# A change to a kernel

A Trainium2 kernel in raw Bass. Each change is traced through the code before it is run; then its result is given, and at the end why.

## The inputs

From the reference program:

~~~python
D_MODEL = 1024
BATCH = 1
SEQ = 2048
DEPTH = 2
RET_HEADS = 4
RET_QK_DIM = 64
RET_V_DIM = 128
RET_CHUNK = 128
MLA_HEADS = 4
MLA_Q_RANK = 384
MLA_KV_RANK = 256
MLA_NOPE_DIM = 128
MLA_ROPE_DIM = 64
MLA_V_DIM = 128
ATTN_BLOCK = 128
ROPE_DIM = 64
ROPE_BASE = 10000.0
CONV_WIDTH = D_MODEL
CONV_KERNEL = 31
EPS = 1e-6
RET_WIDTH = RET_HEADS * RET_V_DIM
MLA_WIDTH = MLA_HEADS * MLA_V_DIM
MIX_WIDTH = RET_WIDTH + MLA_WIDTH
EV_SPLITS = (RET_HEADS * RET_QK_DIM, RET_HEADS * RET_QK_DIM, RET_WIDTH, RET_WIDTH,
             MLA_Q_RANK, MLA_KV_RANK, MLA_ROPE_DIM, MLA_WIDTH)
EV_IN_WIDTH = 2 * RET_HEADS * RET_QK_DIM + 2 * RET_WIDTH + MLA_Q_RANK + MLA_KV_RANK + MLA_ROPE_DIM + MLA_WIDTH
OD_IN_WIDTH = 3 * CONV_WIDTH
N_EVEN = (DEPTH + 1) // 2
N_ODD = DEPTH // 2
kernel_name = 'hybrid_retention_mla_conformer_encoder'
~~~

The reference program's inputs, by name, type and shape:

~~~text
x: float32 [1, 2048, 1024]
c: float32 [1, 1024]
positions: int32 [1, 2048]
ada_w: float32 [2, 1024, 3072]
ada_b: float32 [2, 3072]
pre_g: float32 [2, 1024]
post_g: float32 [2, 1024]
ev_w_in: float32 [1, 1024, 2752]
ev_dec_f: float32 [1, 4]
ev_dec_b: float32 [1, 4]
ev_q_norm_g: float32 [1, 384]
ev_w_uq: float32 [1, 384, 768]
ev_kv_norm_g: float32 [1, 256]
ev_w_ukv: float32 [1, 256, 1024]
ev_w_out: float32 [1, 1024, 1024]
od_w_in: float32 [1, 1024, 3072]
od_b_in: float32 [1, 3072]
od_dw_w: float32 [1, 31, 1024]
od_dw_b: float32 [1, 1024]
od_ln_g: float32 [1, 1024]
od_ln_b: float32 [1, 1024]
od_w_out: float32 [1, 1024, 1024]
~~~

## The kernel

This version passes the check below. Parts that the changes do not touch are left out, as marked.

~~~python
import math
from contextlib import ExitStack
import concourse.bass as bass
from concourse import mybir
F32 = mybir.dt.float32
F32R = mybir.dt.float32r
I32 = mybir.dt.int32
ALU = mybir.AluOpType
ACT = mybir.ActivationFunctionType
AX = mybir.AxisListType
P = 128
D = 1024
S = 2048
NT = S // P
KD = D // P
# ... lines 16 to 19 left out
NOPE, ROPE = 128, 64
# ... lines 21 to 23 left out
RET_COLS = 2 * H * DK + 2 * H * DV
MLA_COLS = QR + KVR + ROPE + H * DV
SCALE = float(NOPE + ROPE) ** -0.5
BANK = 512
C_ID, C_ONE, C_FWD, C_BWD, C_IDX, C_FREQ = 0, P, 2 * P, 3 * P, 4 * P, 4 * P + 4
C_END = C_FREQ + HALF
K_C, K_ADAB, K_PRE, K_LNG, K_LNB = 0, KD, 7 * KD, 9 * KD, 10 * KD
K_ODD, O_DWB, O_BIN, O_END = 11 * KD, TAPS, TAPS + 1, TAPS + 4
K_QG = K_ODD + KD * O_END
K_KVG = K_QG + QR // P
# ... lines 34 to 42 left out
def lined_up(at):
    return at + (RESIDUE - at) % LINE
class Room:
    def __init__(self, nc, *spans):
        self.nc = nc
        self.spans = [list(x) for x in spans]
    def take(self, name, shape, dt=F32):
        size = 4 * math.prod(shape[1:])
        for span in self.spans:
            at = lined_up(span[0]) if size >= LINE else (span[0] + 31) // 32 * 32
            if at + size <= span[1]:
                span[0] = at + size
                return self.nc.alloc_sbuf_tensor_at(name, shape, dt, offset=at)
        raise ValueError(f"no room for {name}: {self.spans}")
# ... lines 57 to 60 left out
def counters(nc, ctx):
    taken = []
    def end():
        nc.clear_and_free_semaphores(taken)
        nc.all_engine_barrier()
    def sem(name):
        taken.append(nc.alloc_semaphore(name=name))
        return taken[-1]
    ctx.callback(end)
    return sem
def open_store(nc, ctx, early):
    st = Store()
    def sb(name, shape, dt=F32):
        return ctx.enter_context(nc.sbuf_tensor(name, shape, dt))
    def sb_early(name, shape, dt=F32):
        return early.enter_context(nc.sbuf_tensor(name, shape, dt))
    st.const = sb("const", [P, C_FWD])
    st.cols = sb("cols", [P, K_END])
    st.silu_c = sb("silu_c", [P, KD])
    st.gain = sb("gain", [P, 2, KD])
    st.shift = sb("shift", [P, 2, KD])
    st.gate = [sb("gate0", [P, D])]
    st.q_w = sb("q_w", [P, H, 2])
    st.k_w = sb("k_w", [P, H, 2])
    st.c_w = sb("c_w", [P, 2, H])
    st.held = ctx.enter_context(nc.semaphore("held"))
    st.neg_half = sb("neg_half", [P, 8])
    st.tail = sb("tail", [P, 8])
    st.lg = sb("lg", [P, 2 * H])
    st.early_at = nc.sbuf_base
    st.cos = sb_early("cos", [P, NT, HALF])
    st.sin = sb_early("sin", [P, NT, HALF])
    st.table = sb_early("table", [P, C_END - C_FWD])
    st.decay = sb_early("decay", [P, H, P])
# ... lines 95 to 97 left out
    st.h_t = dram("h_t", [NT, P, D])
    st.ret_pack = dram("ret_pack", [NT, P, RP_END])
    st.mix = dram("mix", [S, D])
    st.q_t = dram("q_t", [H, P, S])
    st.k_t = dram("k_t", [H, P, S])
    st.qr_t = dram("qr_t", [H, ROPE, S])
    st.v = dram("v", [S, H * DV])
    st.mla_gate = dram("mla_gate", [S, H * DV])
    st.x1 = dram("x1", [S, D])
    st.conv = dram("conv", [KD, P, S])
    st.odd_gate = dram("odd_gate", [KD, P, S])
    return st
def setup(nc, st, const, cols, row, positions, turning, ada_w, layer, w, w_hi, w_lo, w_raw, w_in, xt, x_pieces, xn, ps_h, spare):
    with ExitStack() as ctx:
# ... lines 112 to 118 stand in the diff
        ang, turns_i, turns, red, bit = turning
        low = sb("low", [P, 2 * H])
# ... lines 121 to 127 left out
        ada = sb("ada", [P, NW, 2 * D])
# ... lines 129 to 131 left out
        sq = xn[:]
        ssq, ms, rstd = [[sb(f"{n}_x{i}", [P, 1]) for i in range(2)] for n in ("ssq", "ms", "rstd")]
# ... lines 134 to 137 left out
        x_ahead = [sem(f"x_ahead{i}") for i in range(2)]
        ada_in = [sem(f"ada_in{i}") for i in range(NW)]
# ... lines 140 to 153 left out
        sq_done = sem("sq_done")
        ms_done = sem("ms_done")
        rstd_done = sem("rstd_done")
        xn_done = sem("xn_done0")
        x0_turned = sem("x0_turned")
        w0_in = [sem(f"w0_in{k}") for k in range(KD // 2)]
# ... lines 160 to 164 left out
        def place(k):
            return k if k < NW else k - NW + NPE
        @block.sync
        def _(sp):
# ... lines 169 to 173 left out
            sp.dma_start(xt[:, 0, :], x_pieces[0]).then_inc(x_ahead[0], 16)
            def load_w(j, k, arrived):
# ... lines 176 to 187 stand in the diff
        @block.scalar
        def _(act):
# ... lines 190 to 192 left out
            act.activation(tiny[:, 1, :], tiny[:, 0, :], ACT.Exp, scale=-1.0).then_inc(a_step, 1)
            act.wait_ge(x_ahead[0], 16)
            act.activation(sq, xt[:, 0, :], ACT.Square, accum_out=ssq[0][:]).then_inc(sq_done, 1)
            act.wait_ge(rstd_done, 1)
            act.activation(xn[:], xt[:, 0, :], ACT.Copy, scale=rstd[0][:]).then_inc(xn_done, 1)
            act.wait_ge(e_ready, 1)
# ... lines 199 to 216 stand in the diff
            def norm(i):
                pool.wait_ge(sq_done, i + 1)
                pool.tensor_scalar(ms[i][:], ssq[i][:], 1.0 / D, EPS, ALU.mult, ALU.add).then_inc(ms_done, 1)
                pool.wait_ge(ms_done, i + 2)
                pool.tensor_tensor(rstd[i][:], ms[i][:], st.neg_half[:, 0:1], ALU.pow).then_inc(rstd_done, 1)
            norm(0)
# ... lines 223 to 233 left out
            for i, c in enumerate((-0.0019350051879882812, -3.0199159819e-07)):
                pool.wait_ge(red_step, 2 + i)
# ... lines 236 to 241 stand in the diff
            pool.wait_ge(bit_ready, 4)
# ... lines 243 to 249 stand in the diff
            pe.matmul(dec_ps[:, 0:2 * H], ones[0:1, :], dec_row[:],
                      start=True, stop=True).then_inc(dec_done, 1)
            pe.wait_ge(xn_done, 1)
            for k in range(KD):
                mm = pe.transpose(ps_h[k // 4][:, (k % 4) * P:(k % 4 + 1) * P], xn[:, k * P:(k + 1) * P], ident)
            mm.then_inc(x0_turned, 1)
            pe.wait_ge(c_ready, 1)
            for k in range(NPE):
                pe.wait_ge(ada_in[k], 16)
                for m in range(2 * KD):
                    mm = pe.matmul(mod_ps[:, m * NPE + k:m * NPE + k + 1], ada[:, k, m * P:(m + 1) * P], st.silu_c[:, k:k + 1],
                                   start=True, stop=True)
            mm.then_inc(mod_first, 1)
            pe.wait_ge(mod_sum, KD - NPE)
# ... lines 264 to 268 left out
        def _(dve):
# ... lines 270 to 313 left out
            for k in range(NPE, KD):
                dve.wait_ge(ada_in[place(k)], 16 if k < NW else 32)
                if k == NPE:
                    ins = dve.tensor_scalar(acc_ps[:], ada[:, k, :], st.silu_c[:, k:k + 1], None, ALU.mult)
                else:
                    dve.wait_ge(mod_sum, k - NPE)
                    ins = dve.scalar_tensor_tensor(acc if k == KD - 1 else acc_ps[:], ada[:, place(k), :],
# ... lines 321 to 330 stand in the diff
                dve.wait_ge(mod_turned, m + 1)
                ins = dve.tensor_reduce(mods[:, 4 * m:4 * m + 4], acc_ps[:, m * BANK:(m + 1) * BANK].rearrange("p (a b) -> p a b", b=P),
# ... lines 333 to 335 left out
            b0 = K_ADAB + layer * 3 * KD
            dve.tensor_tensor(st.shift[:, layer, :], mods[:, 0:KD], st.cols[:, b0:b0 + KD], ALU.add)
# ... lines 338 to 343 stand in the diff
            return ctx.enter_context(nc.sbuf_tensor(name, shape, dt))
        sem = counters(nc, ctx)
        ssq = sb("ssq", [P, 2])
        ms = sb("ms", [P, 2])
        rstd = sb("rstd", [P, 2])
# ... lines 349 to 356 left out
        def bank(name):
            return ctx.enter_context(nc.psum_tensor(name, [P, BANK], F32))
# ... lines 359 to 439 left out
            def norm(t, s, pair):
                if not (isinstance(t, int) and t < 2):
                    act.wait_ge(x_in[s], 16 * pair)
                act.activation(xn[:], xt[:, s, :], ACT.Square, accum_out=ssq[:, s:s + 1]).then_inc(ss_ready, 1)
                act.wait_ge(rstd_ready, t + 1)
                act.wait_ge(h_turned, t)
                act.activation(xn[:], xt[:, s, :], ACT.Copy, scale=rstd[:, s:s + 1]).then_inc(xn_ready, 1)
# ... lines 447 to 682 left out
def project_mla(nc, st, w_in, w_uq, w_ukv, first_raw, h_hi, h_lo, pack, in_raw, kr_keep, early, k_in, q_in, begun):
    with ExitStack() as ctx:
        def sb(name, shape, dt=F32):
            return ctx.enter_context(nc.sbuf_tensor(name, shape, dt))
        sem = counters(nc, ctx)
# ... lines 688 to 706 left out
        ssq = sb("ssq2", [P, 2])
        ms = sb("ms2", [P, 2])
        rstd = sb("rstd2", [P, 2])
        cn = sb("cn", [P, QR + KVR])
        kr = sb("kr", [P, 2, HALF])
        ct_hi, ct_lo, kn, qn, turned = in_raw
# ... lines 713 to 717 left out
        def bank(name):
            return ctx.enter_context(nc.psum_tensor(name, [P, BANK], F32))
# ... lines 720 to 771 left out
        turned_stored, rows_stored = begun.turned_stored, begun.rows_stored
        ident = st.const[:, C_ID:C_ID + P]
        tail_view = w_in.rearrange("(k a p) n -> k p a n", p=P, a=2)
        uq_view = w_uq.rearrange("(k p) n -> p k n", p=P)
        ukv_view = w_ukv.rearrange("(k p) n -> p k n", p=P)
        row_tiles = {n: a.rearrange("(n p) d -> n p d", p=P) for n, a in
                     (("mix", st.mix), ("v", st.v), ("mg", st.mla_gate))}
# ... lines 779 to 784 stand in the diff
                tile(t, t % 2, t // 2)
            with eng.Fori(1, NT // 2 - 1) as j:
# ... lines 787 to 790 left out
        def _(sp):
# ... lines 792 to 798 left out
            def store_turned(t, s):
                hold(sp, st, tq_out, t + 1)
                hold(sp, st, tk_out, 2 * t + 2)
                for view, b, n in ((k_view, 4, 4), (q_view, 0, 4), (qr_view, 8, 2)):
                    src = turned[s][:, b * P:(b + n) * P]
                    sp.dma_start(view[t], src.rearrange("p (b t) -> p b t", b=n)).then_inc(turned_stored[s], 16)
            def first_group():
                sp.wait_ge(mix_ready, NT - 1)
                sp.wait_ge(fwd_done, NT - 1)
                for s in range(2):
                    sp.wait_ge(turned_stored[s], 48 * 6)
                (q, qr, *ks) = early
# ... lines 811 to 815 left out
            def tile(t, s, pair):
# ... lines 817 to 821 left out
                if not (isinstance(t, int) and t == 0):
                    store_turned(t - 1, 1 - s)
                for name, src, ready in (("mg", mg, mg_out), ("mix", mixr, mix_ready), ("v", v_sb, v_out)):
                    hold(sp, st, ready, t + 1)
                    dst = row_tiles[name][t]
                    sp.dma_start(dst[:, 0:H * DV], src[:]).then_inc(rows_stored, 16)
            for k in range(KD // 2):
                sp.dma_start(wi_raw[:, 2 * k:2 * k + 2, LORA:], tail_view[k][:, :, RET_COLS + LORA:RET_COLS + MLA_COLS])\
                  .then_inc(tail_in[k], 16)
# ... lines 831 to 837 stand in the diff
            def split_h(t, s):
                act.wait_ge(ht_in, 16 * (t - 1))
                act.wait_ge(mg_done, t)
                act.activation(h_hi[s][:], ht[:], ACT.Copy).then_inc(hi_ready, 1)
            def turns_out(t, s, pair):
                act.wait_ge(tk_done, t + 1)
                act.wait_ge(turned_stored[s], 48 * pair)
                act.activation(turned[s][:, 4 * P:8 * P], ps_tk[:], ACT.Copy).then_inc(tk_out, 1)
                act.wait_ge(tr_done, t + 1)
                act.activation(turned[s][:, 8 * P:10 * P], ps_tr[:, 0:2 * P], ACT.Copy)
                act.activation(kr_keep[s * ROPE:(s + 1) * ROPE, bass.ds(pair * P, P)], ps_tr[0:ROPE, 2 * P:3 * P], ACT.Copy)\
                   .then_inc(tk_out, 1)
            def tile(t, s, pair):
                act.wait_ge(cq_done, t + 1)
                act.activation(cn[:, 0:QR], ps_cq[:, 0:QR], ACT.Square, accum_out=ssq[:, 0:1]).then_inc(ss_ready, 1)
                act.wait_ge(ckv_done, t + 1)
                act.wait_ge(ss_ready, 2 * t + 1)
                act.activation(cn[:, QR:], ps_ckv[:, 0:KVR], ACT.Square, accum_out=ssq[:, 1:2]).then_inc(ss_ready, 1)
# ... lines 856 to 858 left out
                act.activation(cn[:, 0:QR], ps_cq[:, 0:QR], ACT.Copy, scale=rstd[:, 0:1])
                act.activation(kr[:].rearrange("p a f -> p (a f)"), ps_ckv[:, KVR:KVR + ROPE], ACT.Copy)
                act.activation(cn[:, QR:], ps_ckv[:, 0:KVR], ACT.Copy, scale=rstd[:, 1:2]).then_inc(cn_ready, 1)
# ... lines 862 to 874 left out
                ends = isinstance(t, int) and t == NT - 1
# ... lines 876 to 888 left out
            def split_up():
                act.wait_ge(ukv_in, 16)
                for k in range(KVR // P):
                    act.activation(ukv_hi[:, k, :], ukv_raw[:, k, :], ACT.Copy,
                                   scale=st.cols[:, K_KVG + k:K_KVG + k + 1]).then_inc(up_hi, 1)
                act.wait_ge(uq_in, 16)
                for k in range(QR // P):
                    act.activation(uq_hi[:, k, :], uq_raw[:, k, :], ACT.Copy,
                                   scale=st.cols[:, K_QG + k:K_QG + k + 1]).then_inc(up_hi, 1)
# ... lines 898 to 907 left out
        def _(pool):
            def tile(t, s, pair):
                hold(pool, st, ss_ready, 2 * t + 2)
                pool.tensor_scalar(ms[:, 0:1], ssq[:, 0:1], 1.0 / QR, EPS, ALU.mult, ALU.add)
                pool.tensor_scalar(ms[:, 1:2], ssq[:, 1:2], 1.0 / KVR, EPS, ALU.mult, ALU.add).then_inc(ms_ready, 1)
                hold(pool, st, ms_ready, t + 1)
                pool.tensor_tensor(rstd[:], ms[:], st.neg_half[:, 0:2], ALU.pow).then_inc(rstd_ready, 1)
# ... lines 915 to 918 left out
                ends = isinstance(t, int) and t == NT - 1
                if ends:
                    pool.wait_ge(mg_done, NT)
# ... lines 922 to 934 stand in the diff
                pool.wait_ge(tail_hi, k + 1)
                pool.tensor_tensor(wi_lo[:, *at], wi_raw[:, *at], wi_hi[:, *at].bitcast(F32), ALU.subtract).then_inc(mg_lo, 1)
            over_tiles(pool, tile)
        @block.vector
        def _(dve):
            def split_h(t, s):
                hold(dve, st, hi_ready, t + 1)
                dve.tensor_tensor(h_lo[s][:], ht[:], h_hi[s][:].bitcast(F32), ALU.subtract).then_inc(lo_ready, 1)
            def tile(t, s, pair):
# ... lines 944 to 979 left out
                ends = isinstance(t, int) and t == NT - 1
# ... lines 981 to 1135 left out
        src = kr_keep[a * ROPE:(a + 1) * ROPE, 2 * q * P:2 * (q + 1) * P].rearrange("p (n t) -> p n t", t=P)
# ... lines 1137 to 1140 left out
        src = kr_keep[a * ROPE:(a + 1) * ROPE, 2 * q * P:2 * (q + 1) * P].rearrange("p (n t) -> p n t", t=P)
        dve.wait_ge(begun.kr_hi, 4 * q + 2 * a + 2)
        high = kr_rows(tensor, rows, q, a).bitcast(F32)
# ... lines 1144 to 1148 left out
def k_low(pool, begun, k_st, q):
    c = slice(q * BANK, (q + 1) * BANK)
    pool.wait_ge(begun.khi_done, q + 1)
    pool.tensor_tensor(begun.k_lo[:, c], k_st[:], begun.k_hi[:, c].bitcast(F32), ALU.subtract).then_inc(begun.klo_done, 1)
# ... lines 1153 to 1168 left out
        return nc.alloc_sbuf_tensor_at(name, [P, n], F32R, offset=offset)
    def sem(name):
        return ctx.enter_context(nc.semaphore(name))
# ... lines 1172 to 1176 left out
        sem(n) for n in ("khi_done", "klo_done", "kr_hi", "kr_ready", "rot_hi", "rot_ready", "qhi_done", "qlo_first")]
    f.turned_stored = [sem(f"turned_stored{i}") for i in range(2)]
    f.rows_stored = sem("rows_stored")
    return f
def attention(nc, st, ada_w, acc, kr_keep, early_at, early, k_in, q_in, begun, w_out, w_raw, w_lo, mix, mix_in, xt, x, x_in, out_stored):
    with ExitStack() as ctx:
        def sb(name, shape, dt=F32):
            return ctx.enter_context(nc.sbuf_tensor(name, shape, dt))
        sem = counters(nc, ctx)
# ... lines 1186 to 1200 left out
        w_hi = nc.alloc_sbuf_tensor_at("wo_hi", [P, KD, D], F32R, offset=w_hi_at)
# ... lines 1202 to 1221 left out
        def bank(name):
            return ctx.enter_context(nc.psum_tensor(name, [P, BANK], F32))
# ... lines 1224 to 1253 left out
        k_view = st.k_t.rearrange("h p (q t) -> h q p t", t=BANK)
        v_view = st.v.rearrange("(q b p) (h d) -> h q p b d", p=P, b=QB, d=DV)
        q_view = st.q_t.rearrange("h p (g t) -> h g p t", t=GQ)
        qr_view = st.qr_t.rearrange("h r (g t) -> h g r t", t=GQ)
# ... lines 1258 to 1291 left out
        def first(n):
# ... lines 1293 to 1298 left out
        def _(sp):
            def load_k(m4, q):
                sp.dma_start(k_st[q][:], k_view[m4 // QB][q]).then_inc(k_in[q], 16)
            def load_v(m4, q):
                sp.dma_start(v_st[q][:], v_view[m4 // QB][q]).then_inc(v_in[q], 16)
            def load_q(m):
                sp.dma_start(q_st[:], q_view[m // QB][m % QB]).then_inc(q_in, 16)
                sp.dma_start(qr_st[0:ROPE, :], qr_view[m // QB][m % QB]).then_inc(q_in, 16)
                sp.dma_start(qr_st[ROPE:P, :], qr_view[m // QB][m % QB]).then_inc(q_in, 16)
            def group(n, s, score, values, write):
                if isinstance(n, int) and n == NG:
                    sp.wait_ge(s_done, 16 * NG)
                    for (k, c), arrived in zip(pieces[:KD], wo_in[:KD]):
                        sp.dma_start(w_raw[:, k, c], w_out[k * P:(k + 1) * P, c]).then_inc(arrived, 16)
                for b in range(QB):
# ... lines 1314 to 1337 left out
                    if isinstance(n, int) and n == NG and b == 1:
                        for (k, c), arrived in zip(pieces[KD:], wo_in[KD:]):
                            sp.dma_start(w_raw[:, k, c], w_out[k * P:(k + 1) * P, c]).then_inc(arrived, 16)
                        sp.wait_ge(q_ready, NG)
                        sp.wait_ge(rot_ready, NG)
                        sp.wait_ge(klo_done, 4 * NG)
                        sp.wait_ge(out_stored, 16 * (NG - 3))
# ... lines 1345 to 1350 stand in the diff
            sp.wait_ge(begun.rows_stored, 48 * NT)
            for q in range(QB):
# ... lines 1353 to 1356 left out
        def _(act):
# ... lines 1358 to 1360 left out
            def exps(n, s, b, kb):
# ... lines 1362 to 1366 left out
                act.activation(probs[s][b][:, kb * BANK:(kb + 1) * BANK], bank_of(n, b, kb), ACT.Exp, bias=bias[b % 2][:],
                               scale=SCALE, accum_out=sums[s][:, b, kb:kb + 1]).then_inc(exp_done, 1)
# ... lines 1369 to 1373 left out
            def w_piece(n, b, i):
                for j in w_steps(n, b)[i:i + 1]:
# ... lines 1376 to 1381 left out
                    act.activation(w_hi[:, k, c], w_raw[:, k, c], ACT.Copy).then_inc(wohi_done, 1)
            def group(n, s, score, values, write):
                for b in range(QB):
                    turned = turned_in(n, b, values, write)
# ... lines 1386 to 1521 left out
        def _(pe):
# ... lines 1523 to 1562 left out
            def group(n, s, score, values, write):
                for b in range(QB):
                    turned = turned_in(n, b, values, write)
# ... lines 1566 to 1596 left out
        return w_hi, w_hi_at
def even_out(nc, st, x, acc, h_all, w_hi, w_lo, low, high, ps_a, ps_b, xn, xt1, wp, wp_src, mix, mix_in, xt0, x_in, out_stored):
    with ExitStack() as ctx:
        def sb(name, shape, dt=F32):
            return ctx.enter_context(nc.sbuf_tensor(name, shape, dt))
        sem = counters(nc, ctx)
        xt = [xt0, xt1]
        m_hi = [low.take(f"m_hi{i}", [P, D], F32R) for i in range(2)]
        m_lo0 = low.take("m_lo0", [P, D], F32R)
        ssy, msy, ry, ssx, msx, rx = small = [st.tail[:, i:i + 1] for i in range(6)]
        sq = high.take("sq_e", [P, D])[:]
        post_at = lined_up(high.spans[0][0])
        post = nc.alloc_sbuf_tensor_at("post", [P, D], F32, offset=post_at)
        m_lo = [m_lo0, high.take("m_lo1", [P, D], F32R)]
        scale1 = high.take("scale_e", [P, KD])
        mods = high.take("mods_e", [P, 2 * KD])
        x1 = [acc[:, i * D:(i + 1) * D] for i in range(2)]
        ps_y = [ps_a[:, 0:D], ps_b[:, 0:D]]
        ps_m = ps_a[:, D:2 * D]
        ps_x = ps_b[:, D:2 * D]
        wp_raw, wp_hi, wp_lo = wp
        row_in = sem("row_in")
# ... lines 1619 to 1627 left out
        mhi_done = sem("mhi_done")
        mlo_done = sem("mlo_done")
# ... lines 1630 to 1688 left out
        def _(act):
            def split_mix(t, s):
                act.wait_ge(m_turned, t + 1)
                if not (isinstance(t, int) and t < 2):
                    act.wait_ge(y_done, t - 1)
                act.activation(m_hi[s][:], ps_m[:], ACT.Copy).then_inc(mhi_done, 1)
            def next_norm(t, s):
                act.wait_ge(x1_done, t + 1)
                act.activation(sq, x1[s], ACT.Square, accum_out=ssx).then_inc(ssx_done, 1)
                act.wait_ge(rx_done, t + 1)
                act.wait_ge(x_turned, t)
                act.activation(xn[:], x1[s], ACT.Copy, scale=rx).then_inc(xn_done, 1)
            def turned_out(t):
                act.wait_ge(x_turned, t + 1)
                for k in range(KD):
                    ins = act.activation(h_all[:, k, bass.ds(t * P, P)], ps_x[:, k * P:(k + 1) * P], ACT.Identity,
                                         scale=st.gain[:, 1, k:k + 1], bias=st.shift[:, 1, k:k + 1])
                ins.then_inc(h_done, 1)
            def tile(t, s, pair, first, ahead):
# ... lines 1708 to 1713 left out
                if ahead:
                    act.wait_ge(y_done, t + 1)
                    act.activation(sq, ps_y[s][:], ACT.Square, accum_out=ssy).then_inc(ssy_done, 1)
# ... lines 1717 to 1726 left out
        def _(pool):
            def rstd(ss, ms, r, n, before, mid, done):
# ... lines 1729 to 1732 left out
            def tile(t, s, pair, first, ahead):
                if not first:
                    rstd(ssx, msx, rx, t, ssx_done, msx_done, rx_done)
# ... lines 1736 to 1739 left out
                rstd(ssy, msy, ry, t + 1, ssy_done, msy_done, ry_done)
                hold(pool, st, yn_done, t + 1)
                hold(pool, st, x_in[s], 16 * pair + 16)
                pool.tensor_tensor(x1[s], x1[s], xt[s][:], ALU.add).then_inc(x1_done, 1)
            over_tiles(pool, tile)
        @block.vector
        def _(dve):
            def split_mix(t, s):
# ... lines 1748 to 1757 stand in the diff
                    dve.tensor_tensor(st.gate[1][:], ps_x, st.gate[1][:], ALU.mult).then_inc(gate_ready, 1)
                hold(dve, st, ry_done, t + 1)
                hold(dve, st, x1_stored[s], 16 * pair)
                if not first:
# ... lines 1762 to 1768 left out
            split_mix(0, 0)
            reduce_mods(0)
# ... lines 1771 to 1776 stand in the diff
            reduce_mods(1)
            b0 = K_ADAB + 3 * KD
# ... lines 1779 to 1787 left out
        def _(pe):
# ... lines 1789 to 1802 left out
            def tile(t, s, pair, first, ahead):
# ... lines 1804 to 1824 left out
                if first:
# ... lines 1826 to 1838 left out
                mm.then_inc(gate_done, 1)
            turn_mix(0, 0, 0)
# ... lines 1841 to 1851 stand in the diff
        G_TAPS = 11
        V_TAPS = TAPS - G_TAPS
# ... lines 1854 to 1864 left out
        SLOTS = [(i, tb) for i in range(2) for tb in range(2)] + [(i, tb) for tb in range(2, TB) for i in range(2)]
        SLOTS += whole(B, 1) + whole(A, 1)
        for c, before in ((2, whole(G, 0)[0:3]), (3, whole(G, 0)[3:4]), (4, whole(G, 1)), (5, whole(G, 2)[0:3]),
                          (6, whole(G, 2)[3:4]), (7, whole(G, 3))):
# ... lines 1869 to 1872 left out
        NSLOT = len(SLOTS)
        HALF_READ = NSLOT - 6
# ... lines 1875 to 1881 stand in the diff
        for i in range(1, 3):
            at = lined_up(low.spans[0][0])
            wp_lo.append(low.take(f"wp_lo{i}", [P, KD, P], F32R))
            wp_raw.append(nc.alloc_sbuf_tensor_at(f"wp_raw{i}", [P, KD, P], F32, offset=at))
            wp_hi.append(low.take(f"wp_hi{i}", [P, KD, P], F32R))
        product = [low.take(f"product{h}", [P, HS]) for h in range(2)]
        u = [high.take("u0", [P, S + 2 * PAD])]
        conv_g = high.take("conv_g", [P, S])
        conv_o = [low.take("conv_o0", [P, HS])[:], high.take("conv_o1", [P, HS])[:]]
        u.append(high.take("u1", [P, S + 2 * PAD]))
        gate = [st.gate[0][:, i * BANK:(i + 1) * BANK] for i in range(2)]
        ps = [ps_a[:, n * BANK:(n + 1) * BANK] for n in range(NB)]
        acc = [ps_b[:, h * HS:(h + 1) * HS] for h in range(2)]
        ssy, msy, ry, ssx, msx, rx = tail["small"]
        y15, x15, xt15, xn15, ps_x15 = tail["y"], tail["x1"], tail["xt"], tail["xn"], tail["ps_x"]
# ... lines 1897 to 1908 left out
        added = sem("added")
        conv_done = sem("conv_done")
# ... lines 1911 to 1917 stand in the diff
        x_added = sem("x_added")
        x_squared = sem("x_squared")
# ... lines 1920 to 1924 left out
        w_view = w_in.rearrange("(k p) (a c m) -> a c p k m", p=P, a=3, m=P)
# ... lines 1926 to 1960 left out
        def _(sp):
            def load_w(i):
                m, c = PARTS[i]
                sp.dma_start(wp_raw[places[i]][:], w_view[SRC[m]][c]).then_inc(wp_in[places[i]], 16)
# ... lines 1965 to 2046 left out
        def _(act):
# ... lines 2048 to 2069 left out
            def gated(s, c, tb):
# ... lines 2071 to 2076 left out
                act.dma_start(st.odd_gate[c][:, tb * BANK:(tb + 1) * BANK], gate[n % 2]).then_inc(gate_stored[n % 2], 16)
            def next_w(ks):
                for k in ks:
                    act.wait_ge(next_in[k], 16)
                    act.activation(w_hi[:, k, :], w_raw[:, k, :], ACT.Copy).then_inc(o.whi_done, 1)
            def high(tb, ks):
                c = slice(tb * BANK, (tb + 1) * BANK)
                for k in ks:
                    act.activation(h_hi[:, k, c], h_all[:, k, c], ACT.Copy).then_inc(hhi_done, 1)
            def turned_out(t):
                for k in range(KD):
                    ins = act.activation(h_all[:, k, t * P:(t + 1) * P], ps_x15[:, k * P:(k + 1) * P], ACT.Identity,
                                         scale=st.gain[:, 1, k:k + 1], bias=st.shift[:, 1, k:k + 1])
                ins.then_inc(h_ready, 1)
            high(0, range(0, 3))
            act.activation(product[0][:], y15, ACT.Square, accum_out=ssy).then_inc(y_squared, 1)
# ... lines 2093 to 2097 left out
            act.activation(product[1][:], x15, ACT.Square, accum_out=ssx).then_inc(x_squared, 1)
            sigmoid(0, 0, 0)
            act.wait_ge(x_rstd, 2)
            act.activation(xn15[:], x15, ACT.Copy, scale=rx).then_inc(x_normed, 1)
# ... lines 2102 to 2106 left out
            high(3, range(KD))
            split_w(2)
            act.wait_ge(pads_done, 4)
            for s, (i, tb) in enumerate(SLOTS):
# ... lines 2111 to 2119 left out
                if s == NSLOT - 5:
                    next_w(range(0, 3))
                if s == NSLOT - 4:
# ... lines 2123 to 2125 left out
                if s == TURN_N - 1:
                    act.wait_ge(o.n_turned, 1)
                    for k in range(KD):
# ... lines 2129 to 2136 stand in the diff
                s = slot_of(PARTS.index((A, c)), tb)
                dve.wait_ge(z_done, s + 1)
# ... lines 2139 to 2180 left out
            def norm(t):
                dve.wait_ge(o.rv_done, t + 1)
                if t == 0:
                    dve.wait_ge(conv_stored[0], 16 * KD)
                dve.wait_ge(o.n_turned, t)
                dve.tensor_scalar(o.nt[:], o.ps_v, o.mv[:, 0:1], o.rv[:, 1:2], ALU.subtract, ALU.mult).then_inc(o.n_done, 1)
# ... lines 2187 to 2263 left out
def odd_tiles(nc, ctx, st, room, soon, ps_b, out):
    o = Store()
    def at(name, offset, shape=(P, KD, P), dt=F32):
        return nc.alloc_sbuf_tensor_at(name, list(shape), dt, offset=offset)
    def sem(name):
        return ctx.enter_context(nc.semaphore(name))
# ... lines 2270 to 2274 left out
    o.m_hi = [at("mo_hi0", soon.u1, dt=F32R), room.take("mo_hi1", [P, KD, P], F32R)]
    o.m_lo = [at("mo_lo0", soon.u1 + 4 * D, dt=F32R), room.take("mo_lo1", [P, KD, P], F32R)]
    o.xt = [at("x_o0", soon.conv_o1, (P, D)), room.take("x_o1", [P, D])]
    o.yn = room.take("yn_o", [P, D])
    o.res = [room.take(f"res{i}", [P, D]) for i in range(2)]
    small = Room(nc, (soon.small, soon.small + 512))
    o.stats = small.take("stats_o", [P, 2, 6])
    o.mv = small.take("mv_o", [P, 2])
    o.rv = small.take("rv_o", [P, 2])
    o.ssy, o.msy, o.ry = [small.take(f"{n}_o", [P, 1]) for n in ("ssy", "msy", "ry")]
    o.ps_v, o.ps_n = ps_b[:, 0:D], ps_b[:, D:2 * D]
    o.whi_done = sem("wzhi_done")
    o.wlo_done = sem("wzlo_done")
# ... lines 2288 to 2293 stand in the diff
    o.var_done = sem("var_done")
    o.rv_done = sem("rv_done")
# ... lines 2296 to 2299 left out
    o.mhi_done = sem("mohi_done")
    o.mlo_done = sem("molo_done")
# ... lines 2302 to 2306 left out
def odd_out(nc, st, w_hi, w_lo, o, ps_a):
    with ExitStack() as ctx:
        sem = counters(nc, ctx)
        vt, gt, xt, nt, act_t, m_t, m_hi, m_lo, yn, res = o.vt, o.gt, o.xt, o.nt, o.act_t, o.m_t, o.m_hi, o.m_lo, o.yn, o.res
# ... lines 2311 to 2313 left out
        n_done, n_turned, act_done, m_done, mhi_done, mlo_done = o.n_done, o.n_turned, o.act_done, o.m_done, o.mhi_done, o.mlo_done
# ... lines 2315 to 2335 left out
        def _(sp):
# ... lines 2337 to 2344 left out
            def load_x(t, s):
                sp.dma_start(xt[s][:], x1_tiles[t]).then_inc(x_in[s], 16)
            def tile(t, s, pair, ahead):
                if ahead >= 4:
                    load_v(t + 4, s)
                if ahead >= 2:
                    load_g(t + 2, s)
                hold(sp, st, res_done, t + 1)
                sp.dma_start(out_tiles[t], res[s][:]).then_inc(res_stored[s], 16)
# ... lines 2354 to 2359 stand in the diff
        @block.scalar
        def _(act):
            def activate(t):
# ... lines 2363 to 2366 left out
                for k in range(KD):
                    ins = act.activation(act_t[:, k, :], ps_n[:, k * P:(k + 1) * P], ACT.Silu,
                                         scale=st.cols[:, K_LNG + k:K_LNG + k + 1], bias=st.cols[:, K_LNB + k:K_LNB + k + 1])
# ... lines 2370 to 2375 left out
            def tile(t, s, pair, ahead):
                if ahead >= 1:
# ... lines 2378 to 2381 left out
                act.activation(act_t[:].rearrange("p k t -> p (k t)"), ps_y[s], ACT.Square, accum_out=ssy[:]).then_inc(ssy_done, 1)
            over_tiles(act, tile)
        @block.gpsimd
        def _(pool):
# ... lines 2386 to 2395 left out
            def tile(t, s, pair, ahead):
# ... lines 2397 to 2407 left out
                pool.tensor_tensor(res[s][:], yn[:], xt[s][:], ALU.add).then_inc(res_done, 1)
            over_tiles(pool, tile)
        @block.vector
        def _(dve):
            def norm(t):
                hold(dve, st, v_turned, t + 1)
                for n in range(2):
                    ins = dve.bn_stats(stats[:, n, :], ps_v[:, n * BANK:(n + 1) * BANK])
                ins.then_inc(stats_done, 1)
                hold(dve, st, stats_done, t + 1)
                dve.bn_aggr(mv[:], stats[:].rearrange("p a b -> p (a b)")).then_inc(mv_done, 1)
                hold(dve, st, rv_done, t + 1)
                hold(dve, st, n_turned, t)
                dve.tensor_scalar(nt[:], ps_v, mv[:, 0:1], rv[:, 1:2], ALU.subtract, ALU.mult).then_inc(n_done, 1)
# ... lines 2422 to 2500 left out
def hybrid_trunk(nc, consts, columns, rows, positions, x, ada_w, ev_w_in, ev_w_uq, ev_w_ukv, ev_w_out,
                 od_w_in, od_w_out, out):
    with ExitStack() as ctx:
        early = ExitStack()
        st = open_store(nc, ctx, early)
        st.rows = rows
        shared, weights, raws = ExitStack(), ExitStack(), ExitStack()
        shared.enter_context(nc.sbuf_tensor("to_line", [P, (lined_up(nc.sbuf_base) - nc.sbuf_base) // 4], F32))
        spare = nc.alloc_sbuf_tensor_at("mod_sums", [P, 2 * D], F32, offset=nc.sbuf_base)
        h_hi = [shared.enter_context(nc.sbuf_tensor(f"h_hi{i}", [P, KD, P], F32R)) for i in range(2)]
        h_lo = [shared.enter_context(nc.sbuf_tensor(f"h_lo{i}", [P, KD, P], F32R)) for i in range(2)]
# ... lines 2512 to 2515 left out
        w_hi = weights.enter_context(nc.sbuf_tensor("w1_hi", [P, KD, RET_COLS], F32R))
        w1_at = (nc.sbuf_base + 31) // 32 * 32
        w_lo = weights.enter_context(nc.sbuf_tensor("w1_lo", [P, KD, RET_COLS], F32R))
        w_raw = nc.alloc_sbuf_tensor_at("w1_raw", [P, KD, RET_COLS], F32, offset=w1_at)
        xt = weights.enter_context(nc.sbuf_tensor("xt", [P, 2, D], F32))
        xn = weights.enter_context(nc.sbuf_tensor("xn", [P, D], F32))
        ps_h = [weights.enter_context(nc.psum_tensor(f"ps_h{i}", [P, BANK], F32)) for i in range(2)]
        x_pieces = [x[(NT - 1 - i) * P:(NT - i) * P, :] for i in range(2)]
        w_in = [weights.enter_context(nc.semaphore(f"w1_in{j}")) for j in range(3)]
# ... lines 2525 to 2532 left out
        kr_keep = raws.enter_context(nc.sbuf_tensor("kr_keep", [P, S // 2], F32, side="right"))
        first_raw = raws.enter_context(nc.sbuf_tensor("first_raw", [P, KD, lora], F32, side="right"))
# ... lines 2535 to 2538 left out
        ahead = [(first_raw[:, k:k + 4, :], first_view[:, k:k + 4, RET_COLS:RET_COLS + lora]) for k in (0, 4)]
# ... lines 2540 to 2546 left out
        k_in = [ctx.enter_context(nc.semaphore(f"k_in{i}")) for i in range(4)]
        q_in = ctx.enter_context(nc.semaphore("q_in"))
        begun = first_scores(nc, ctx, lined_up(st.early_at), early_at)
# ... lines 2550 to 2553 left out
        KB = 1024
        ctx.enter_context(nc.sbuf_tensor("to_line2", [P, (lined_up(nc.sbuf_base) - nc.sbuf_base) // 4], F32))
        base = nc.sbuf_base
        with ExitStack() as modulation:
            acc = modulation.enter_context(nc.sbuf_tensor("mod_acc", [P, 3 * D], F32, side="right"))
            acc_at, end = nc.sbuf_top, nc.sbuf_top + 12 * KB
            w_raw, w_lo = [nc.alloc_sbuf_tensor_at(n, [P, KD, D], dt, offset=base) for n, dt in (("wo_raw", F32), ("wo_lo", F32R))]
            low = Room(nc, (base + 32 * KB, base + 48 * KB))
            mix = [low.take(f"mix_e{i}", [P, D]) for i in range(2)]
            xt0 = low.take("x_e0", [P, D])
            mix_in = [ctx.enter_context(nc.semaphore(f"mix_in{i}")) for i in range(2)]
            x_in = [ctx.enter_context(nc.semaphore(f"xe_in{i}")) for i in range(2)]
            out_stored = ctx.enter_context(nc.semaphore("out_stored"))
            w_hi, w_hi_at = attention(nc, st, ada_w[1], acc, kr_keep, early_at, first_in, k_in, q_in, begun, ev_w_out, w_raw, w_lo,
# ... lines 2568 to 2570 left out
        h_all = nc.alloc_sbuf_tensor_at("h_all", [P, KD, S], F32, offset=h_at)
        st.gate.append(nc.alloc_sbuf_tensor_at("gate1", [P, D], F32, offset=after_h))
        wp = [nc.alloc_sbuf_tensor_at(n, [P, KD, P], dt, offset=after_h + at * KB)
              for n, dt, at in (("wp_raw0", F32, 8), ("wp_hi0", F32R, 4), ("wp_lo0", F32R, 8))]
        wp_src = od_w_in.rearrange("(k p) (a c m) -> a c p k m", p=P, a=3, m=P)[1][0]
        xn = nc.alloc_sbuf_tensor_at("xn_e", [P, D], F32, offset=acc_at - 4 * KB)
        xt1 = nc.alloc_sbuf_tensor_at("x_e1", [P, D], F32, offset=acc_at + 8 * KB)
        ps_a, ps_b = [ctx.enter_context(nc.psum_tensor(n, [P, 4 * BANK], F32)) for n in ("ps_a", "ps_b")]
        low = Room(nc, (low.spans[0][0], w_hi_at))
        high = Room(nc, (after_h + 12 * KB, acc_at - 4 * KB))
        tail = even_out(nc, st, x, acc, h_all, w_hi, w_lo, low, high, ps_a, ps_b, xn, xt1, wp, wp_src, mix, mix_in, xt0, x_in, out_stored)
        h_lo = nc.alloc_sbuf_tensor_at("h_left", [P, KD, S], F32R, offset=h_at)
        h_hi = nc.alloc_sbuf_tensor_at("ho_hi", [P, KD, S], F32R, offset=base)
        w_place = [P, KD, 2, D]
        w_raw = nc.alloc_sbuf_tensor_at("w_last", w_place, F32, offset=h_at)[:, :, 0, :]
        w_lo = nc.alloc_sbuf_tensor_at("w_last_lo", w_place, F32R, offset=h_at)[:, :, 0, :]
        w_hi = nc.alloc_sbuf_tensor_at("w_last_hi", w_place, F32R, offset=base)[:, :, 0, :]
        low = Room(nc, (base + 64 * KB, h_at))
        high = Room(nc, (after_h + 12 * KB, end))
        soon = Store()
        soon.product = lined_up(base + 80 * KB)
        soon.conv_o0 = soon.product + 8 * KB
        soon.small = soon.conv_o0 + 4 * KB
        soon.u0 = lined_up(after_h + 12 * KB)
        soon.conv_g = lined_up(soon.u0 + 4 * (S + 2 * PAD))
        soon.conv_o1 = soon.conv_g + 8 * KB
# ... lines 2597 to 2603 stand in the diff
def kernel(**inputs):
    import numpy as np
# ... lines 2606 to 2615 left out
~~~

## The check

Each version is built for the chip and then run in the instruction-level simulator with its race detector on. The run must end, and the outputs must be finite and agree with the reference within bounds. A version can fail by a data race, a semaphore race, a deadlock, NaN or inf, wrong values, a read of memory that it has not written, or a refusal by the build. The simulator fills memory that was never written with NaN and refuses most reads of bytes that still belong to an earlier tile.

## Change 1, to the kernel above

~~~diff
--- before.py
+++ after.py
@@ -112,7 +112,7 @@
         def sb(name, shape, dt=F32):
             return ctx.enter_context(nc.sbuf_tensor(name, shape, dt))
         sem = counters(nc, ctx)
-        NW, NPE = 5, 2
+        NW, NPE = 6, 2
         dec_row = sb("dec_row", [1, 2 * H])
         pos_i = sb("pos_i", [P, NT], I32)
         pos = sb("pos", [P, NT])
@@ -176,12 +176,13 @@
                 sp.dma_start(w_raw[:, 2 * k:2 * k + 2, j * BANK:(j + 1) * BANK],
                              w_view[k][:, :, j * BANK:(j + 1) * BANK]).then_inc(arrived, 16)
             for k in range(KD):
+                if k == NW:
+                    sp.dma_start(xt[:, 1, :], x_pieces[1]).then_inc(x_ahead[1], 16)
                 if k >= NW:
-                    load_w(0, k - NW, w0_in[k - NW])
                     sp.wait_ge(mod_sum, k - NW + 1)
                 sp.dma_start(ada[:, place(k), :], ada_view[k][:, 0:2 * D]).then_inc(ada_in[place(k)], 16)
-            load_w(0, 3, w0_in[3])
-            sp.dma_start(xt[:, 1, :], x_pieces[1]).then_inc(x_ahead[1], 16)
+            for k in range(KD // 2):
+                load_w(0, k, w0_in[k])
             for j in range(1, 3):
                 for k in range(KD // 2):
                     load_w(j, k, w_in[j])
@@ -199,18 +200,18 @@
             act.activation(st.q_w[:], expq[:], ACT.Exp)
             act.activation(st.k_w[:], expk[:], ACT.Exp)
             act.activation(st.c_w[:].rearrange("p d h -> p (d h)"), expw[:], ACT.Exp).then_inc(a_step, 1)
+            act.wait_ge(x_ahead[1], 16)
+            act.wait_ge(x0_turned, 1)
+            act.activation(sq, xt[:, 1, :], ACT.Square, accum_out=ssq[1][:]).then_inc(sq_done, 1)
+            act.wait_ge(rstd_done, 2)
+            act.activation(xn[:], xt[:, 1, :], ACT.Copy, scale=rstd[1][:])
             for k in range(KD // 2):
                 at = slice(2 * k, 2 * k + 2), slice(0, BANK)
                 act.wait_ge(w0_in[k], 16)
                 act.activation(w_hi[:, *at], w_raw[:, *at], ACT.Copy).then_inc(whi_done, 1)
-            act.wait_ge(x_ahead[1], 16)
-            act.wait_ge(x0_turned, 1)
-            act.activation(sq, xt[:, 1, :], ACT.Square, accum_out=ssq[1][:]).then_inc(sq_done, 1)
             act.wait_ge(red_step, 5)
             act.activation(st.sin[:].rearrange("p t f -> p (t f)"), red[:, 0, :], ACT.Sin)
             act.activation(st.cos[:].rearrange("p t f -> p (t f)"), red[:, 1, :], ACT.Sin)
-            act.wait_ge(rstd_done, 2)
-            act.activation(xn[:], xt[:, 1, :], ACT.Copy, scale=rstd[1][:])
         @block.gpsimd
         def _(pool):
             pool.memset(st.neg_half[:], -0.5).then_inc(ms_done, 1)
@@ -236,6 +237,8 @@
                 pool.tensor_scalar(bit[:], turns[:], c, None, ALU.mult).then_inc(bit_ready, 1)
                 pool.wait_ge(bit_ready, 2 + i)
                 pool.tensor_tensor(red[:], red[:], bit[:], ALU.add).then_inc(red_step, 1)
+                if i == 0:
+                    norm(1)
             pool.wait_ge(red_step, 4)
             pool.tensor_scalar(red[:, 0, :], red[:, 0, :], 3.1415925, -3.1415925, ALU.min, ALU.max)
             pool.tensor_scalar(red[:, 1, :], red[:, 1, :], 1.5707963267948966, 3.1415925, ALU.add, ALU.min).then_inc(bit_ready, 1)
@@ -243,7 +246,6 @@
             pool.tensor_scalar(red[:, 1, :], red[:, 1, :], -3.1415925, None, ALU.max).then_inc(red_step, 1)
             pool.wait_ge(whi_done, 1)
             pool.tensor_tensor(w_lo[:, 0:2, 0:BANK], w_raw[:, 0:2, 0:BANK], w_hi[:, 0:2, 0:BANK].bitcast(F32), ALU.subtract)
-            norm(1)
         @block.tensor
         def _(pe):
             pe.wait_ge(small_in, 80)
@@ -321,10 +323,12 @@
                                                    st.silu_c[:, k:k + 1], acc_ps[:], ALU.mult, ALU.add)
                 ins.then_inc(mod_sum, 1)
             folds()
-            for k in range(1, KD // 2):
+            def first_lo(k):
                 at = slice(2 * k, 2 * k + 2), slice(0, BANK)
                 dve.wait_ge(whi_done, k + 1)
                 dve.tensor_tensor(w_lo[:, *at], w_raw[:, *at], w_hi[:, *at].bitcast(F32), ALU.subtract)
+            first_lo(1)
+            first_lo(2)
             dve.wait_ge(mod_first, 1)
             step(dve.tensor_reduce(mods_pe[:], mod_ps[:, 0:2 * KD * NPE].rearrange("p (m k) -> p m k", k=NPE), AX.X, ALU.add))
             for m in range(4):
@@ -338,6 +342,7 @@
             step(dve.tensor_tensor(scale1[:], mods[:, KD:2 * KD], st.cols[:, b0 + KD:b0 + 2 * KD], ALU.add))
             dve.scalar_tensor_tensor(st.gain[:, layer, :], scale1[:], 1.0,
                                      st.cols[:, K_PRE + layer * KD:K_PRE + (layer + 1) * KD], ALU.add, ALU.mult)
+            first_lo(3)
 def project_retention(nc, st, x, xt, xn, ps_h, w_hi, w_lo, w_raw, w_in, h_hi, h_lo, pack, ahead, ada_w):
     with ExitStack() as ctx:
         def sb(name, shape, dt=F32):
@@ -779,6 +784,7 @@
         q_view = st.q_t.rearrange("h p (n t) -> n p h t", t=P)
         k_view = st.k_t.rearrange("h p (n t) -> n p h t", t=P)
         qr_view = st.qr_t.rearrange("(b h) r (n t) -> n (h r) b t", h=2, t=P)
+        begun.last_turned, begun.last_rows = turned[1], ((k_view, 4, 4), (q_view, 0, 4), (qr_view, 8, 2))
         block = ctx.enter_context(nc.Block())
         def over_tiles(eng, tile):
             for t in range(3):
@@ -831,7 +837,6 @@
             sp.dma_start(ukv_raw[:], ukv_view).then_inc(ukv_in, 16)
             sp.dma_start(uq_raw[:], uq_view).then_inc(uq_in, 16)
             over_tiles(sp, tile)
-            store_turned(NT - 1, 1)
             sp.wait_ge(turned_stored[0], 48 * NT // 2)
         @block.scalar
         def _(act):
@@ -922,13 +927,12 @@
                     k_low(pool, begun, early[2], 0)
                 hold(pool, st, ro_ready, t + 1)
                 pool.tensor_tensor(mixr[:], mixr[:], pack[s][:, RP_G:RP_G + BANK], ALU.mult).then_inc(mix_ready, 1)
-                if ends:
-                    k_low(pool, begun, early[3], 1)
                 hold(pool, st, rot_mul, 2 * t + 2)
                 hold(pool, st, tr_done, t)
                 pool.tensor_tensor(rot[:, :, 0], rc[:, :, 0], rs[:, :, 1], ALU.subtract)
                 pool.tensor_tensor(rot[:, :, 1], rc[:, :, 1], rs[:, :, 0], ALU.add).then_inc(rot_done, 1)
                 if ends:
+                    k_low(pool, begun, early[3], 1)
                     k_low(pool, begun, early[4], 2)
             for k in range(KD // 4):
                 at = slice(2 * k, 2 * k + 2), slice(MG, MLA_COLS)
@@ -1345,6 +1349,9 @@
                         for i in range(2):
                             sp.dma_start(mix[i][:], st.mix[i * P:(i + 1) * P, :]).then_inc(mix_in[i], 16)
                         sp.dma_start(xt[:], x[0:P, :]).then_inc(x_in, 16)
+            for view, b, n in begun.last_rows:
+                src = begun.last_turned[:, b * P:(b + n) * P]
+                sp.dma_start(view[NT - 1], src.rearrange("p (b t) -> p b t", b=n)).then_inc(begun.turned_stored[1], 16)
             for i in range(2):
                 sp.wait_ge(begun.turned_stored[i], 48 * NT // 2)
             load_k(0, QB - 1)
@@ -1748,10 +1755,10 @@
                 hold(dve, st, mhi_done, t + 1)
                 dve.tensor_tensor(m_lo[s][:], ps_m[:], m_hi[s][:].bitcast(F32), ALU.subtract).then_inc(mlo_done, 1)
             def tile(t, s, pair, first, ahead):
-                if ahead:
+                if not ahead:
+                    return
+                if not first:
                     split_mix(t + 1, 1 - s)
-                else:
-                    return
                 if isinstance(t, int) and t == 1:
                     dve.wait_ge(gate_done, 2)
                     dve.wait_ge(row_in, 32)
@@ -1771,6 +1778,7 @@
             dve.wait_ge(bias_in, 32)
             dve.tensor_tensor(st.gate[0][0:1, :], st.gate[0][0:1, :], xn[0:1, :], ALU.add).then_inc(bias_done, 1)
             dve.tensor_tensor(acc[0:1, 2 * D:3 * D], acc[0:1, 2 * D:3 * D], sq[0:1, :], ALU.add).then_inc(bias_done, 1)
+            split_mix(1, 1)
             dve.wait_ge(gate_done, 1)
             dve.wait_ge(row_in, 32)
             dve.tensor_tensor(st.gate[0][:], ps_x, post[:], ALU.mult).then_inc(gate_ready, 1)
@@ -1841,11 +1849,11 @@
             turn_mods(0)
             over_tiles(pe, tile)
         return dict(y=ps_y[1], x1=x1[1], xt=xt1, xn=xn, ps_x=ps_x, small=small)
-def odd_in(nc, st, w_in, h_all, h_lo, h_hi, w_next, w_raw, w_hi, w_lo, tail, low, high, ps_a, ps_b, wp, o):
+def odd_in(nc, st, w_in, h_all, h_lo, h_hi, w_next, w_raw, w_hi, w_lo, tail, low, high, ps_a, ps_b, wp, o, later):
     with ExitStack() as ctx:
         def sb(name, shape, dt=F32):
             return ctx.enter_context(nc.sbuf_tensor(name, shape, dt))
-        sem = counters(nc, ctx)
+        sem = counters(nc, later)
         TB = S // BANK
         HS = S // 2
         NB = 4
@@ -1875,7 +1883,7 @@
         BEGINS = (6, 17, 28, 38, 49, 59, 70, 80)
         U_AT = (24, 24, 22, 26, 27, 23, 27)
         LAST = KD - 1
-        TURN_V, TURN_N, TURN_V1 = NSLOT - 8, NSLOT - 5, NSLOT - 3
+        TURN_V, TURN_N, TURN_V1 = NSLOT - 8, NSLOT - 5, NSLOT - 2
         STATS_AT, STATS_ADDS, NORM_AT = V_TAPS + 11, 7, V_TAPS + 15
         LATE = 3
         wp_raw, wp_hi, wp_lo = [[x] for x in wp]
@@ -1911,7 +1919,7 @@
         conv_stored = [sem(f"conv_stored{h}") for h in range(2)]
         next_in = [sem(f"next_in{k}") for k in range(KD)]
         gate_done = sem("gate_done_o")
-        gate_stored = [sem(f"gate_stored{i}") for i in range(2)]
+        gate_stored = o.gate_stored
         y_squared = sem("y_squared")
         y_rstd = sem("y_rstd")
         y_scaled = sem("y_scaled")
@@ -2129,8 +2137,6 @@
                         ins = act.activation(o.act_t[:, k, :], o.ps_v[:, k * P:(k + 1) * P], ACT.Silu,
                                              scale=st.cols[:, K_LNG + k:K_LNG + k + 1], bias=st.cols[:, K_LNB + k:K_LNB + k + 1])
                     ins.then_inc(o.act_done, 1)
-            for i in range(2):
-                act.wait_ge(gate_stored[i], 16 * 2 * KD)
         @block.vector
         def _(dve):
             def glu(c, tb):
@@ -2288,6 +2294,7 @@
     o.v_in = [sem(f"vt_in{i}") for i in range(2)]
     o.g_in = [sem(f"gt_in{i}") for i in range(2)]
     o.x_in = [sem(f"xo_in{i}") for i in range(2)]
+    o.gate_stored = [sem(f"gate_stored{i}") for i in range(2)]
     o.v_turned = sem("v_turned")
     o.stats_done = sem("stats_done_o")
     o.mv_done = sem("mv_done_o")
@@ -2354,6 +2361,8 @@
                 if ahead >= 2:
                     load_x(t + 2, s)
             load_x(1, 1)
+            for i in range(2):
+                sp.wait_ge(o.gate_stored[i], 16 * 2 * KD)
             over_tiles(sp, tile)
             for s in range(2):
                 sp.wait_ge(res_stored[s], 16 * NT // 2)
@@ -2597,7 +2606,7 @@
         soon.u1 = soon.conv_o1 + 4 * KB
         room = Room(nc, (base + 64 * KB, soon.product), (after_h + 4 * KB, soon.u0))
         o = odd_tiles(nc, ctx, st, room, soon, ps_b, out.rearrange("a s d -> (a s) d"))
-        odd_in(nc, st, od_w_in, h_all, h_lo, h_hi, od_w_out, w_raw, w_hi, w_lo, tail, low, high, ps_a, ps_b, wp, o)
+        odd_in(nc, st, od_w_in, h_all, h_lo, h_hi, od_w_out, w_raw, w_hi, w_lo, tail, low, high, ps_a, ps_b, wp, o, ctx)
         odd_out(nc, st, w_hi, w_lo, o, ps_a)
 ARRAYS = ("consts", "columns", "rows", "positions", "x", "ada_w", "ev_w_in", "ev_w_uq", "ev_w_ukv", "ev_w_out",
           "od_w_in", "od_w_out")
~~~

### Trace

1. Hunks in order.
   - setup: `NW` goes from 5 to 6, so `ada` grows by 8 KiB.
   - sp: the `xt[:, 1, :]` load comes before `ada` load 6, and all four `load_w(0, k)` follow the `ada` loads.
   - act: the second Square and Copy precede the `w_hi` splits. pool: `norm(1)` sits inside the reduction loop.
   - dve: `first_lo(1)`, `first_lo(2)` stay early and `first_lo(3)` goes last.
   - project_mla: the last `store_turned` moves into attention's sp; `k_low(.., 1)` moves behind `rot_done`.
   - even_out dve: `split_mix(1, 1)` leaves tile 0 and goes in front of the `gate_done` wait.
   - odd_in: semaphores live in `later`, `TURN_V1` is NSLOT-2, and the `gate_stored` wait moves to odd_out's sp.

2. Do the `ada` slots still rotate safely? `place(6)` = 2 and `place(7)` = 3. sp waits `mod_sum` >= 1 before load 6 and >= 2 before load 7. dve increments `mod_sum` after consuming k=2, then k=3. dve waits 32 on `ada_in[2]` and `ada_in[3]` for k=6 and 7. PE reads slots 0 and 1, which are never reloaded. This holds. The space total cannot be formed: the allocations at 2512-2515 and the origin of `turning` are left out.

3. Can setup stall now? sp issues the x load at k=6, before the first `mod_sum` wait. act waits `x_ahead[1]` and `x0_turned`, then Square raises `sq_done` to 2. pool in `norm(1)` waits `sq_done` 2. `ms_done` counts memset 1, norm(0) 2, norm(1) 3, and the wait is `i + 2` = 3. `rstd_done` 2 then frees act's Copy. `red_step` is 3 after i=0, which meets i=1's wait. PE's transposes need `xn_done` and the decay matmul, and no printed line there needs pool's later steps. Square overwrites `xn` only after `x0_turned`. No printed cycle exists.

4. `first_lo(3)`: it waits `whi_done` 4, which act gives after `w0_in[3]`. sp issues those loads after `mod_sum` >= 2. `w_lo` shares its bytes with `w_raw`, but act has read the piece before the increment. Closed by `dve.wait_ge(whi_done, k + 1)`.

5. The last turned store. Inside project_mla, tile t stores t-1, so t=15 stores 14. `turned_stored[0]` gets 8 x 48 = 384 and `turned_stored[1]` gets 7 x 48 = 336. Attention adds three DMAs for 384, and `sp.wait_ge(begun.turned_stored[i], 48 * NT // 2)` asks for 384. The stores are issued before that wait, so there is no hang. Could attention overwrite `turned[1]` first? The earlier version also left this store in flight across the block end, since only index 0 was waited for. Attention's allocations are left out, so this stays a modest risk. The dropped waits on `tq_out` and `tk_out` rest on the block end.

6. `k_low(pool, begun, early[3], 1)` still runs between q=0 and q=2 and waits `khi_done` 2. Rotation no longer sits behind it. `klo_done` order is kept. Whether PE needs `klo_done` 2 before `tr_done` 15 is in left-out lines.

7. even_out, the moved `split_mix(1, 1)`. Its body is `hold(dve, st, mhi_done, t + 1)` and then a write of `m_lo[s]`, here `m_lo[1]`, 4 KiB. Is that memory free at this point? The allocation reads:
   `sq = high.take("sq_e", [P, D])[:]`
   `post_at = lined_up(high.spans[0][0])`
   `post = nc.alloc_sbuf_tensor_at("post", [P, D], F32, offset=post_at)`
   `m_lo = [m_lo0, high.take("m_lo1", [P, D], F32R)]`.
   `post` does not advance the span. `take` computes `at = lined_up(span[0])` for a large tensor, with the same `span[0]`. So `m_lo[1]` starts exactly at `post_at`, and both cover 4096 bytes per partition. They are the same bytes.

8. Who uses `post`, and when? dve now does:
   `split_mix(1, 1)`
   `dve.wait_ge(gate_done, 1)`
   `dve.wait_ge(row_in, 32)`
   `dve.tensor_tensor(st.gate[0][:], ps_x, post[:], ALU.mult)`.
   Before the change, `split_mix(1, 1)` ran in tile 0, reached after this multiply, so `post` was dead by then. Now the low part of mix tile 1 lands on `post` before it is read.

9. Is there an order between the row load and the new write? `row_in` 32 is what announces that the rows have landed, and dve waits for it only after `split_mix(1, 1)`. The write depends on `mhi_done` 2, which comes from act after `m_turned` 2, a chain of mix loads and transposes. Neither printed line involves `row_in`. The Trainium skill's DMA page on bandwidth and descriptors says only the full completion count shows that the data landed, and that DMAs on the same engines are not ordered with each other. So the DMA writing `post` and dve writing `m_lo[1]` are two unordered writers. The issue lines of that DMA are left out, yet no printed wait joins them.

10. What if a hidden wait did order the load first? Then the multiply reads the residue `ps_m - m_hi` in place of the post-norm row, and `gate[0]` is wrong for every tile of layer 0. If the load came last, `m_lo[1]` would hold the row, and tile 1's product would be wrong. Either order spoils a value.

11. Could the move also deadlock? `turn_mix(1)` on PE might need `reduce_mods(1)`, which dve reaches later. Those PE lines are left out, so this is possible but not shown. For later tiles `if not first: split_mix(t + 1, 1 - s)` covers t+1 = 2..15. Tile 15 returns, so the split count stays 16.

12. odd_in: `gate_stored[i]` is raised by act's DMAs, 16 x 16 = 256 in all each. odd_out's sp waits `16 * 2 * KD` = 256 before its tiles. The semaphores come from odd_tiles' `sem` on `ctx`, so they outlive odd_in. Counters on `later` are cleared at the outer end. Gate loads issued ahead of that wait lie in left-out lines. `TURN_V1` at NSLOT-2 shifts a PE turn by one slot, and its partners are left out too.

13. Weighing. The bytes shared by `post` and `m_lo[1]` are certain from printed lines, and the write now precedes both the `row_in` wait and the read. The unordered pair, row DMA against the dve write, should be met first as a data race. If a hidden wait orders the pair, the multiply's read of `post` after the split's write of the same bytes is the next fault. The PE order in even_out and the late `turned[1]` store are lesser risks. The forecast is a data race in even_out.

Verdict before the run: it fails with a data race (chance of passing: 4 in 100).

### Result

The version failed with a data race.

~~~text
RaceCondition: Single-core race (core 0)
WRITE(m_lo1_8703) without proper synchronization with prior op WRITE(post_8702) that updates row_in to 16, but this WRITE only waited on row_in >= 0 since its last clear or decrement (289 increments before that are not counted). The prior op is SDMA packets on HWDGE queue of SP (qSPDynamicHW) engines 0,1,2,3,4,5,6,7,8,9,10,11,12,13,14,15 (#462 on engine 0).
Prior Instruction I-8711 :  SP DMACopy out=[dt.float32@post_8702_set:[[1024, 128], [1, 1024]]] in=[dt.float32@in_rows_dram_set+2048:[[0, 128], [1, 1024]]] queue=qSPDynamicHW mode=Copy oob_is_err=True cce_op=AluOpType.bypass single_packet=False ant_dge_precooked=True  update:S[row_in]+=16
Current Instruction I-9168 : DVE TensorTensor wait:S[mhi_done]>=2 out=[dt.float32r@m_lo1_8703_set:[[1024, 128], [1, 1024]]] in=[dt.float32@ps_a_set+1024:[[2048, 128], [1, 1024]], dt.float32@m_hi1_8699_set:[[1024, 128], [1, 1024]]] op=AluOpType.subtract  update:S[mlo_done]++1
  Fil
~~~

## Trying a fix

Steps 7 to 9 found it: I-8711 fills `post`, and I-9168, `split_mix(1, 1)`, writes `m_lo1` there having waited on `row_in` >= 0 only. The write must follow the `row_in` wait and the multiply; after `reduce_mods(1)` it does, still before tile 0.

~~~diff
--- before.py
+++ after.py
@@ -1779,9 +1779,10 @@
             dve.tensor_tensor(st.gate[0][0:1, :], st.gate[0][0:1, :], xn[0:1, :], ALU.add).then_inc(bias_done, 1)
             dve.tensor_tensor(acc[0:1, 2 * D:3 * D], acc[0:1, 2 * D:3 * D], sq[0:1, :], ALU.add).then_inc(bias_done, 1)
-            split_mix(1, 1)
             dve.wait_ge(gate_done, 1)
             dve.wait_ge(row_in, 32)
             dve.tensor_tensor(st.gate[0][:], ps_x, post[:], ALU.mult).then_inc(gate_ready, 1)
             reduce_mods(1)
+            dve.wait_ge(gate_ready, 1)
+            split_mix(1, 1)
             b0 = K_ADAB + 3 * KD
             dve.wait_ge(mod_step, 2)
~~~

The row load is ordered by `row_in` 32, and `gate_ready` 1 marks the end of the read of `post`, so `m_lo1` reuses dead bytes. The number of splits is unchanged, and no space is added. A stall is unlikely: only left-out layer-1 modulation work moves behind the split. The larger risk is a fault the race hid in `odd_in` or `odd_out`, where semaphores, `TURN_V1` and the `gate_stored` wait moved. Chance of passing: 74 in 100.

The patched version passed the check.

The run confirms that the row load and the multiply now precede the write to `m_lo1`; the patched version was not run on a chip. It cures the fault. It gives up the split's place ahead of the `gate_done` wait. The `gate_ready` wait may be more order than needed and was not tested alone; that 1 marks this multiply rests on left-out lines.

## Why change 1 failed

The deciding rule comes from the code and the message: bytes awaiting a reader may not be rewritten, and the write of a DMA on SP's HWDGE queue, as here, and an engine's later write of the same bytes need a wait that orders them, direct or through others. Before the change, program order on the vector engine kept the split behind the `row_in` wait, and `dve.wait_ge(gate_ready, 1)` ahead of the tiles kept it behind the multiply. A chip can be harmed: if the row lands first, as is likely, the split overwrites it, so `st.gate[0]` is built from low parts (not run).

The trace in hindsight. The forecast was right, and steps 7 to 9 decided it.

Step 10's "Either order spoils a value" is not shown by the printed lines: a load landing after the tensor engine had read `m_lo[1]` and before the multiply would spoil neither, and whether that read can come so early lies in left-out lines. The recounts hold: 384 and 336 for `turned_stored`, 16 splits, 256 for `gate_stored`.

Steps 2, 5, 6 and 12 left doubts on unprinted lines: setup space, the late `turned[1]` store, `klo_done` order, the gate loads and the `TURN_V1` turn. The patched version keeps those edits and passed, which settles them for the check only. Step 11's doubt concerns a split ahead of `reduce_mods(1)`. The patched version puts it behind, so its pass does not answer that.

To carry over. When a write is moved earlier on an engine other than the tensor engine, work out which other names share its bytes from the allocation code, and check that every write and read of them that the write used to follow is still complete before its new place, by a wait or an explicit drain.
